# A change to a kernel

A Trainium2 kernel in Tile. Each change is traced through the code before it is run; then its result is given, and at the end why.

## The inputs

From the reference program:

~~~python
D_MODEL = 2048
BATCH = 1
SEQ = 256
DEPTH = 2
ALPHA = (2.0 * DEPTH) ** 0.25
BETA = (8.0 * DEPTH) ** -0.25
LN_EPS = 1e-5
HEAD_DIM = 64
N_HEADS = D_MODEL // HEAD_DIM
N_KV = N_HEADS // 8
GROUP = N_HEADS // N_KV
WINDOW = 128
BLOCK = 128
QKV_DIM = (N_HEADS + 2 * N_KV) * HEAD_DIM
POOL_WINDOWS = (2, 4, 8, 16)
N_POOL_GROUPS = len(POOL_WINDOWS)
POOL_GC = D_MODEL // N_POOL_GROUPS
N_KEYS = 128
N_EXPERTS = N_KEYS * N_KEYS
PEER_HEADS = 8
PEER_TOPK = 16
PEER_DK = 128
PEER_CHUNK = 128
N_ATTN_LAYERS = (DEPTH + 1) // 2
N_POOL_LAYERS = DEPTH // 2
kernel_name = "hybrid_swa_pool_peer_deepnorm"
_drawn_inputs = setup_inputs
def setup_inputs(seed: int = 0) -> dict:
    key = jax.random.key(seed)
    ks = jax.random.split(key, 14)
    f32 = jnp.float32
    x = jax.random.normal(ks[0], (BATCH, SEQ, D_MODEL), f32)
    w_qkv = jax.random.normal(ks[1], (N_ATTN_LAYERS, D_MODEL, QKV_DIM), f32) * D_MODEL ** -0.5
    col_scale = jnp.concatenate([jnp.ones(((N_HEADS + N_KV) * HEAD_DIM,), f32),
                                 jnp.full((N_KV * HEAD_DIM,), BETA, f32)])
    w_qkv = w_qkv * col_scale
    w_o = jax.random.normal(ks[2], (N_ATTN_LAYERS, N_HEADS * HEAD_DIM, D_MODEL), f32) * (
        (N_HEADS * HEAD_DIM) ** -0.5 * BETA)
    sinks = jax.random.normal(ks[3], (N_ATTN_LAYERS, N_HEADS), f32) * 0.5
    pool_w = jax.random.normal(ks[4], (N_POOL_LAYERS, N_POOL_GROUPS, POOL_GC, POOL_GC), f32) * (
        POOL_GC ** -0.5 * BETA)
    pool_scale = 1.0 + 0.02 * jax.random.normal(ks[5], (N_POOL_LAYERS, D_MODEL), f32)
    ln_gain = 1.0 + 0.02 * jax.random.normal(ks[6], (DEPTH, 2, D_MODEL), f32)
    ln_bias = 0.02 * jax.random.normal(ks[7], (DEPTH, 2, D_MODEL), f32)
    peer_w_query = jax.random.normal(ks[8], (DEPTH, D_MODEL, PEER_HEADS * 2 * PEER_DK), f32) * D_MODEL ** -0.5
    peer_sub_keys = jax.random.normal(ks[9], (DEPTH, PEER_HEADS, 2, N_KEYS, PEER_DK), f32) * PEER_DK ** -0.5
    peer_u = jax.random.normal(ks[10], (DEPTH, N_EXPERTS, D_MODEL), f32) * D_MODEL ** -0.5
    peer_v = jax.random.normal(ks[11], (DEPTH, N_EXPERTS, D_MODEL), f32) * (PEER_HEADS ** -0.5 * BETA)
    return {"x": x, "attn_w_qkv": w_qkv, "attn_w_o": w_o, "attn_sinks": sinks,
            "pool_w": pool_w, "pool_scale": pool_scale, "ln_gain": ln_gain, "ln_bias": ln_bias,
            "peer_w_query": peer_w_query, "peer_sub_keys": peer_sub_keys,
            "peer_u": peer_u, "peer_v": peer_v}
def setup_inputs(seed=0):
    import zlib
    import numpy as np
    out = dict(_drawn_inputs(seed))
    spreads = {}
    factors = {'attn_sinks': 6.853, 'pool_scale': 18.957}
    for name, (base, spread) in spreads.items():
        noise = np.random.default_rng([zlib.crc32(name.encode()), seed]).standard_normal(out[name].shape)
        drawn = base * np.exp(spread * noise) if base else spread * noise
        out[name] = __import__('jax').numpy.asarray(drawn.astype(out[name].dtype))
    for name, factor in factors.items():
        out[name] = (out[name] * factor).astype(out[name].dtype)
    return out
~~~

## The kernel

This version passes the check below. Parts that the changes do not touch are left out, as marked.

~~~python
import math
from contextlib import ExitStack
import numpy as np
import concourse.bass as bass
import concourse.tile as tile
from concourse import mybir
from concourse._compat import with_exitstack
F32 = mybir.dt.float32
BF = mybir.dt.bfloat16
F32R = mybir.dt.float32r
I32 = mybir.dt.int32
U32 = mybir.dt.uint32
AF = mybir.ActivationFunctionType
OP = mybir.AluOpType
AX = mybir.AxisListType
PSUM = bass.MemoryType.PSUM
D = 2048
T = 256
NCH = D // 128
# ... lines 20 to 22 left out
KEYS = 128
PH = 8
TOPK = 16
SLOTS = PH * TOPK
WINDOWS = (2, 4, 8, 16)
ALPHA = 4.0 ** 0.25
# ... lines 29 to 31 left out
GX = 512
GU = GX
GV = GX
NDU = (D - GU) // 128
NDV = D - GV
GBUFS = 7
# ... lines 38 to 49 stand in the diff
EXT_LEAD = 6
CATCH = 2
ACT_AT = 1
W_AT = 3
HOT_FROM = 4
HOT_PRE = 6
# ... lines 56 to 60 left out
def shape_constants():
# ... lines 62 to 70 left out
    src = np.arange(256)[:, None]
    t = np.arange(256)[None, :]
    for g, w in enumerate(WINDOWS):
        cnt = np.minimum(t + 1, w)
        m = np.where((src <= t) & (src > t - w), 1.0 / cnt, 0.0) - (src == t)
# ... lines 76 to 78 left out
def rows(ap, n, offset=0):
    return bass.AP(tensor=ap.tensor, offset=ap.offset + offset, ap=[[0, 128], [1, n]])
@with_exitstack
def trunk(ctx: ExitStack, tc: tile.TileContext, I, out):
    nc = tc.nc
    sync, act, dve, pool, pe = nc.sync, nc.scalar, nc.vector, nc.gpsimd, nc.tensor
    cst = ctx.enter_context(tc.tile_pool(name="cst", bufs=1))
    state = ctx.enter_context(tc.tile_pool(name="state", bufs=1))
    sm = ctx.enter_context(tc.tile_pool(name="sm", bufs=1))
    gp = ctx.enter_context(tc.tile_pool(name="gp", bufs=GBUFS))
    blk = ctx.enter_context(tc.tile_pool(name="blk", bufs=2))
    dd = ctx.enter_context(tc.tile_pool(name="dd", bufs=1))
    xrp = ctx.enter_context(tc.tile_pool(name="xrp", bufs=1))
    dram = ctx.enter_context(tc.tile_pool(name="dram", bufs=1, space=bass.MemoryType.DRAM))
    ps = ctx.enter_context(tc.tile_pool(name="ps", bufs=2, space=PSUM))
    ctx.enter_context(tc.manual_schedule())
    xg = [state.tile([128, GX], F32, name=f"xg{c}") for c in range(2)]
    xr = [None, None]
    x_dram = dram.tile([2, 128, D - GX], F32, name="x_dram")
    def xr_tiles():
        for c in range(2):
            xr[c] = xrp.tile([128, D - GX], F32, name=f"xr{c}", tag=f"xr{c}")
    def X(c, lo, hi):
        return xg[c][:, lo:hi] if hi <= GX else xr[c][:, lo - GX:hi - GX]
# ... lines 103 to 109 left out
    def ps_g(*shape):
        return ps.tile([128, *shape], F32, name="psg", tag="g", bufs=2)
    def ps_m(*shape):
        return ps.tile([128, *shape], F32, name="psm", tag="m", bufs=4)
    def ps_s(*shape):
        return ps.tile([128, *shape], F32, name="pss", tag="s", bufs=2)
    def d_tile(k, *shape, dt=F32):
        return dd.tile([128, *shape], dt, name=f"d{k}", tag=f"d{k}")
    def g_tile(*shape):
        return gp.tile([128, *shape], F32, name="gt", tag="g")
    ident = cst.tile([128, 128], F32, name="ident")
# ... lines 121 to 123 left out
    lnT = cst.tile([128, 2, 2, NCH], F32, name="lnT")
    identb = cst.tile([128, 128], BF, name="identb")
    def load_consts():
        C = I["consts"]
        act.dma_start(ident, C[:, C_ID:C_ID + 128])
        act.dma_start(iota, C[:, C_IO:C_IO + 128])
        act.dma_start(pidx, C[:, C_PI:C_PI + 1])
        act.dma_start(lnT.rearrange("p a b d -> p (a b d)"), I["ln_cols"])
        dve.tensor_copy(identb, ident)
        dve.tensor_scalar(npidx, pidx, -1.0, None, op0=OP.mult)
    def flat(t):
        return t.rearrange("p a b -> p (a b)")
    def ln_stats():
        return [sm.tile([128, 4, 6], F32, name=f"st{c}", tag=f"st{c}") for c in range(2)]
    def ln_scales(st):
        mv = sm.tile([128, 2, 2], F32, name="mv", tag="mv")
        for c in range(2):
            dve.bn_aggr(mv[:, c, :], st[c])
        v = sm.tile([128, 2], F32, name="v", tag="lnv")
        dve.tensor_scalar(v, mv[:, :, 1], EPS, None, op0=OP.add)
        r = sm.tile([128, 2], F32, name="r", tag="lnr")
        act.activation(r, v, AF.Sqrt)
        dve.reciprocal(r, r)
        q = sm.tile([128, 2], F32, name="q", tag="lnq")
        dve.tensor_tensor(q, r, r, op=OP.mult)
# ... lines 149 to 172 stand in the diff
        parts = []
# ... lines 174 to 179 stand in the diff
                    for c in range(2):
                        pe.transpose(pt[:, i, c * 128:(c + 1) * 128], X(c, (n + i) * 128, (n + i + 1) * 128), ident)
                for i in range(2):
                    if t is None:
                        u = gp.tile([128, 2, T], F32R, name="xq", tag="g")
                        hi, lo = u[:, 0], u[:, 1]
                    else:
                        hi, lo = t[:, 0, i], t[:, 1, i]
                    g, b = (lnT[:, l, k, n + i:n + i + 1] for k in range(2))
                    act.activation(hi, pt[:, i], AF.Identity, bias=b, scale=g)
                    dve.tensor_scalar(full[:, n + i], pt[:, i], g, b, op0=OP.mult, op1=OP.add)
                    dve.tensor_tensor(lo, full[:, n + i], hi.bitcast(F32), op=OP.subtract)
                    parts.append((hi, lo))
            return parts[d]
        def token_major(k):
            for c in range(2):
                xs = X(c, k * 512, (k + 1) * 512)
                for j, op in enumerate((OP.mult, OP.add)):
                    dve.tensor_tensor(xs, xs, rows_gb[:, j, k * 512:(k + 1) * 512], op=op)
        return chunk, token_major
    def gb_loader(l, s):
        tiles = {}
        def load(k):
            gb = [g_tile(512) for _ in range(2)]
            o = ((l * 2 + s) * D) + k * 512
            sync.dma_start(gb[0], rows(I["ln_gain"], 512, o))
            sync.dma_start(gb[1], rows(I["ln_bias"], 512, o))
            tiles[k] = gb
        def get(k):
            if k not in tiles:
                load(k)
            return tiles[k]
        get.load = load
        return get
    def residual(c, lo, hi, other):
        xs = X(c, lo, hi)
        dve.scalar_tensor_tensor(xs, xs, ALPHA, other, op0=OP.mult, op1=OP.add)
    def split(raw, hi, lo, eng):
        act.copy(hi, raw)
        eng.tensor_tensor(lo, raw, hi.bitcast(F32), op=OP.subtract)
        return hi, lo
    def part(pair, *sl):
        return pair[0][sl], pair[1][sl]
    def matmul3(o, a, b, start, stop):
        pe.matmul(o, a[0], b[0], start=start, stop=False, skip_group_check=True)
        pe.matmul(o, a[0], b[1], start=False, stop=False, skip_group_check=True)
        pe.matmul(o, a[1], b[0], start=False, stop=stop, skip_group_check=True)
    class Pieces:
        def __init__(self, n, fetch, ahead):
            self.n, self.fetch, self.ahead, self.raw, self.parts = n, fetch, ahead, [], []
        def load(self, upto):
            while len(self.raw) < min(upto, self.n):
                self.raw.append(self.fetch(len(self.raw)))
        def split(self, upto, eng):
            self.load(upto)
            while len(self.parts) < min(upto, self.n):
                k = len(self.parts)
                hi, lo = (blk.tile([128, SLOT], F32R, name=q, tag=q, bufs=3) for q in ("hi", "lo"))
                self.parts.append(split(self.raw[k], hi, lo, eng))
                self.load(k + self.ahead)
        def get(self, k, eng=dve):
            self.split(k + LEAD, eng)
            return self.parts[k]
    def weight_pieces(blocks):
        def fetch(k):
            slot = carve(8 * (k // 4 % NW), 4, 512)
            if k % 4 == 0:
                sync.dma_start(flat(slot), blocks[k // 4])
# ... lines 248 to 259 stand in the diff
            load_w(upto)
            while len(parts) < min(upto, len(order)):
# ... lines 262 to 288 stand in the diff
        vt = d_tile(1, 2, NKV * HD)
# ... lines 290 to 306 stand in the diff
        act.copy(vt, pv)
        for j in range(2):
            sync.dma_start(kT[64:128, 2 * j, :], kT[0:64, 2 * j, :])
            sync.dma_start(kT[0:64, 2 * j + 1, :], kT[64:128, 2 * j + 1, :])
        def attend(G, qT):
            S = [fr.tile([128, 8, 128 * (n + 1)], F32, name=f"s{n}", tag=f"s{n}") for n in range(2)]
            hold = {}
            def score(n, m0):
                nk = 128 * (n + 1)
                per = 512 // nk
                pq = [ps_s(per, nk) for _ in range(2)]
                for r in range(2):
                    for m in range(per):
                        pe.matmul(pq[r][:, m, :], qT[64 * r:64 * r + 64, m0 + m, n * 128:(n + 1) * 128],
                                  kT[64 * r:64 * r + 64, G, :nk], start=True, stop=True)
                for m in range(per):
                    for r in range(2):
# ... lines 324 to 346 stand in the diff
                return [(h0 + k // nb, k % nb) for k in range(4)]
            def turn(n, h0):
                pp = ps_s(512)
                for k, (h, b) in enumerate(blocks(n, h0)):
                    pe.transpose(pp[:, k * 128:(k + 1) * 128], S[n][:, h, b * 128:(b + 1) * 128], ident)
                pT = g_tile(4, 128)
                hold["n"] = hold.get("n", 0) + 1
                (act.copy if hold["n"] % 2 else dve.tensor_copy)(flat(pT), pp)
                hold[n, h0] = pT
            def value(n, h0):
                if h0 == 0:
                    hold["po", n] = ps_g(4, 128)
                po = hold["po", n]
                for k, (h, b) in enumerate(blocks(n, h0)):
                    m, r = divmod(h, 2)
                    pe.matmul(po[64 * r:64 * r + 64, m, :], vt[:, b, G * HD:(G + 1) * HD], hold[n, h0][:, k, :],
                              start=b == 0, stop=b == n)
                if h0 + 4 // (n + 1) == 8:
                    cols = (slice(None), slice(4 * G, 4 * G + 4), slice(n * 128, (n + 1) * 128))
                    hi = oT[0][cols]
# ... lines 367 to 376 stand in the diff
                for f, *args in todo.pop(0):
                    f(*args)
        todo = []
        for G in range(NKV):
            pq = [ps_m(2, T) for _ in range(2)]
            for d in range(NCH):
                w = next_w(8 + 8 * G + d // 2)
                xc = part(xs[d // 4], slice(None), d % 4)
                for m in range(4):
# ... lines 386 to 409 stand in the diff
        sync.dma_start(flat(wb), I["consts"][:, C_WB:C_END])
        ws.load(8)
        scs = carve(86, 4, 512)
        sync.dma_start(flat(scs), rows(I["pool_scale"], D))
        st = ln_stats()
        reach = 128 + max(WINDOWS)
        def mix(g):
            pair = []
            for h in range(2):
                pm = ps_s(2, T)
                for i in range(2):
                    d = 4 * g + 2 * h + i
                    pe.matmul(pm[:, i, :reach], X(0, d * 128, (d + 1) * 128), wb[:, g, :reach], start=i == 0,
                              stop=False, skip_group_check=True)
                    pe.matmul(pm[:, i, 128:], X(1, d * 128, (d + 1) * 128), wb[:, g, 256:], start=False,
                              stop=True, skip_group_check=True)
                t = d_tile(2 * (g % 2) + h, 2, 2, T, dt=F32R)
                split(pm, t[:, 0], t[:, 1], dve)
                pair.append(t)
            return pair
        nxt = mix(0)
        for g in range(4):
# ... lines 432 to 434 left out
            py = [ps_m(512) for c in range(2)]
# ... lines 436 to 446 left out
    def peer(l, chunk, token_major, ws, w0):
        ut, vt = I[f"ug{l}"], I[f"vg{l}"]
        def pair(name, dt=F32):
            return [sm.tile([128, SLOTS], dt, name=f"{name}{c}", tag=f"{name}{c}") for c in range(2)]
        gate, hg = pair("gate"), pair("hg")
        ij = [sm.tile([128, 2, SLOTS], F32, name=f"ij{c}", tag=f"ij{c}") for c in range(2)]
        bests = [h.rearrange("p (h k) -> p h k", h=PH) for h in pair("best")]
        jb, ei = pair("jb", BF), pair("ei", I32)
        iT, jT, hT = (sm.tile([128, T], F32, name=n, tag=n) for n in ("iT", "jT", "hT"))
        aT = hT
        def small(shape, name, dt=F32, bufs=2):
            return sm.tile([128, *shape], dt, name=name, tag=name, bufs=bufs)
# ... lines 459 to 468 left out
        issued = []
        used = [0]
        acc = [None]
        def issue(most=AHEAD):
            for _ in range(min(most, routed[0] - len(issued), used[0] + AHEAD - len(issued))):
                kind, c, s = queue[len(issued)]
                issued.append(gather(ut, GU, c, s) if kind == "u" else gather(vt, GV, c, s))
        def gathers(upto):
            while used[0] < min(upto, routed[0]):
                n = used[0]
                issue()
                kind, c, s = queue[n]
                t = issued[n]
                if kind == "u":
                    dve.scalar_tensor_tensor(t, t, 1.0, xg[c][:, :GU], op0=OP.mult, op1=OP.mult,
                                             accum_out=hg[c][:, s:s + 1])
                else:
                    if s == 0:
                        two = d_tile(c, 2, GV)
                        acc[0][c] = [two[:, 0], two[:, 1]]
                    a = acc[0][c][s % 2]
                    w = gate[c][:, s:s + 1]
                    if s == 0:
                        act.activation(a, xg[c][:, :GV], AF.Copy, scale=ALPHA)
                    if s == 1:
                        dve.tensor_scalar(a, t, w, None, op0=OP.mult)
                    else:
                        dve.scalar_tensor_tensor(a, t, w, a, op0=OP.mult, op1=OP.add)
                used[0] = n + 1
            issue()
        keys = carve(92, 16, KEYS)
        def top16(items):
            for b, k, src, scr in items:
                dve.max(b[:, 0:8], src)
            for b, k, src, scr in items:
# ... lines 504 to 509 stand in the diff
                dve.max_index(k[:, 8:16], b[:, 8:16], scr)
        def route_scores(G, q2):
            sc = [ps_s(4, KEYS) for c in range(2)]
            for c in range(2):
                for m in range(4):
                    pe.matmul(sc[c][:, m, :], q2[:, m, c * 128:(c + 1) * 128], keys[:, 4 * G + m, :], start=True,
                              stop=True)
# ... lines 517 to 524 stand in the diff
            sv = [r[c][0].rearrange("p (m k) -> p m k", m=4) for c in both]
            si = [r[c][1].bitcast(U32).rearrange("p (m k) -> p m k", m=4) for c in both]
            sif = [r[c][2].rearrange("p (w u k) -> p w u k", w=2, u=2) for c in both]
            pos = [r[c][3][:, :2 * TOPK].bitcast(U32).rearrange("p (u k) -> p u k", u=2) for c in both]
            ab = [r[c][4].bitcast(U32).rearrange("p (w u k) -> p w u k", w=2, u=2) for c in both]
            abf = [r[c][5].rearrange("p (m k) -> p m k", m=4) for c in both]
            s2 = [carve(112 + 2 * c, 4, KEYS) for c in both]
            cand = [carve(116 + 2 * c, 2 * TOPK, TOPK).rearrange("p (u a) b -> p u a b", u=2) for c in both]
# ... lines 533 to 548 stand in the diff
                dve.tensor_scalar(ab[c][:, 1], pos[c], 15, None, op0=OP.bitwise_and)
                dve.tensor_copy(abf[c], ab[c].rearrange("p w u k -> p (w u) k"))
                dve.tensor_tensor(oh[c], abf[c][:, :, :, None].to_broadcast(wide),
                                  iota[:, None, None, :TOPK].to_broadcast(wide), op=OP.is_equal)
# ... lines 553 to 568 stand in the diff
            dve.tensor_tensor(g, g, den[:, :, None].to_broadcast([128, PH, TOPK]), op=OP.mult)
        raws = []
        def raw_tiles():
            raws[:] = [xrp.tile([128, 3, SLOT], F32, name=f"raw{c}", tag=f"xr{c}") for c in range(2)]
        def table_pieces(tab, n, source):
            def fetch(k):
                t = raws[k % 2][:, k // 2 % 3, :]
                sync.dma_start(t, source(tab, k))
                return t
            return Pieces(n, fetch, RAWS)
# ... lines 579 to 593 stand in the diff
                xc = chunk(d)
                w = ws.get(w0 + NCH * G + d, pool)
                if G == 0 and d == 3:
                    sync.dma_start(flat(keys), I["keysT"][l])
                for m in range(4):
                    matmul3(pq[m // 2][:, m % 2, :], part(w, slice(None), slice(m * 128, (m + 1) * 128)), xc,
# ... lines 600 to 605 stand in the diff
                for c in range(2):
                    sync.dma_start(x_dram[c], xr[c])
                raw_tiles()
                u_pieces.load(RAWS)
# ... lines 610 to 625 stand in the diff
            dve.tensor_copy(jb[c], ij[c][:, 1, :])
        n0 = used[0]
# ... lines 628 to 640 stand in the diff
            pj = ps_s(4, 128)
            for u in range(4):
                pe.matmul(pj[:, u, :], identb[:, tt + u:tt + u + 1].to_broadcast([128, 128]), jb[c],
                          start=True, stop=True)
            oj = blk.tile([128, 4, 128], F32, name="oj", tag=("hi", "lo")[t0 // 4 % 2], bufs=3)
            act.activation(oj, pj, AF.Abs, bias=npidx)
            if unfinished:
                ext_r(unfinished.pop())
            unfinished.append(oj)
            return oj
        unfinished = []
        def ext_r(oj):
            act.activation(oj, oj, AF.Relu, bias=1.0, scale=-1.0)
        def ext_b(t0, oj):
            pm = ps_m(4, 128)
            for u in range(4):
                pe.matmul(pm[:, u, :], oj[:, u, :], HA[:, :, t0 + u], start=True, stop=True)
            for u in range(4):
                t = t0 + u
                jk = small((128,), "jk", BF, bufs=4)
                dve.scalar_tensor_tensor(jk, iota, iT[:, t:t + 1], pm[:, u, :], op0=OP.is_equal, op1=OP.mult,
                                         accum_out=hT[:, t:t + 1])
        def activate(c):
            pt = ps_s(128)
            pe.transpose(pt, hT[:, c * 128:(c + 1) * 128], ident)
            dve.tensor_tensor(hg[c], hg[c], pt, op=OP.add)
            act.activation(hg[c], hg[c], AF.Gelu)
        def weights(c):
            dve.tensor_tensor(gate[c], gate[c], hg[c], op=OP.mult)
            pt = ps_s(128)
# ... lines 671 to 709 left out
        n0 = used[0]
# ... lines 711 to 735 left out
        for _ in range(EXT_LEAD - 2):
            ext()
        def hots(upto):
            while len(o) < min(upto, n_grp):
                k = len(o)
                who = HOT_A if k < half else HOT_B
                o[k] = hot(k, "D" + who[k % len(who)])
# ... lines 743 to 756 left out
                place(4 * (k - 1), done)
            if k + WEIGH_AHEAD < n_grp:
                weigh(k + WEIGH_AHEAD, o[k + WEIGH_AHEAD][1])
            hots(k + 1 + HOT_AHEAD)
            catch_up(CATCH)
        place(T - 4, pa)
# ... lines 763 to 800 stand in the diff
        layer_norm(st, gb, after=store if l == 1 else None)
    with tc.tile_pool(name="fr", bufs=1) as fr:
        xr_tiles()
        st = attention(fr)
    HA = ctx.enter_context(tc.tile_pool(name="big", bufs=1)).tile([128, 128, T], F32, name="HA")
    arena[0] = HA.rearrange("p i t -> p (i t)")
    ws = weight_pieces([I["wq"][0, g, :, p * 2048:(p + 1) * 2048] for g in range(4) for p in range(4)])
    ws.load(8)
    peer(0, *mixer_norm(0, st), ws, 0)
    ws = weight_pieces([I["wpool"][g] for g in range(4)] +
                       [I["wq"][1, g, :, p * 2048:(p + 1) * 2048] for g in range(4) for p in range(4)])
    st = pooling(ws)
    peer(1, *mixer_norm(1, st), ws, 16)
def lay_out(inputs):
# ... lines 815 to 818 left out
    xs = a["x"][0]
    w = a["attn_w_qkv"][0]
    r = {
        "consts": shape_constants(),
        "x": xs,
        "xT": xs.T.reshape(NCH, 128, T).transpose(1, 0, 2).reshape(128, -1),
        "wqkv": pack(np.concatenate([w[:, D:], w[:, :D]], axis=1)),
        "wo": pack(a["attn_w_o"][0]),
# ... lines 827 to 843 left out
def kernel(**inputs):
# ... lines 845 to 848 left out
    I = {k: nc.dram_tensor(f"in_{k}", v.shape, mybir.dt.from_np(v.dtype), kind="ExternalInput").ap()
# ... lines 850 to 855 left out
~~~

## The check

Each version is built for the chip and then run in the instruction-level simulator with its race detector on. The run must end, and the outputs must be finite and agree with the reference within bounds. A version can fail by a data race, a semaphore race, a deadlock, NaN or inf, wrong values, a read of memory that it has not written, or a refusal by the build. The simulator fills memory that was never written with NaN and refuses most reads of bytes that still belong to an earlier tile. Tile gives a tile its slot at its first write; tiles of one tag take their slots in the order in which the code first writes them, while other ready work may be reordered; a deadlock over slots is found when the kernel is built. The race detector takes semaphore waits and drains, with what follows from them, as order. Queue order serves between TensorE's matmuls and transposes, except in the row-tile case below; on another engine it does not order a compute instruction's write after an earlier compute instruction's read, whatever the distance. It also counts as data races, when nothing orders them, two engines on one PSUM bank and 32-partition quadrant, reads included; two matmuls from different row tiles of one tiling mode into one bank and quadrant; and two Pool instructions in which different Q7 cores both read or both write the same 16 partitions, the cores being counted from each operand's start partition. A wait on an engine's compute instruction covers its earlier compute instructions. Most reads of SBUF or PSUM bytes last written under another tensor's name are refused, padding included.

## Change 1, to the kernel above

~~~diff
--- before.py
+++ after.py
@@ -38,12 +38,19 @@
 SLOT = 512
 NW = 8
 Q_RAWS = 24
-QGATHER = 0
-QMID = 0
 AHEAD = 6
 RAWS = 6
-PRE = 10
+PRE = 16
+PRE_SOLO = 3
+PRE_WAIT = 0
+PRE_A = "P"
+PRE_B = "PPD"
+ROUTE_AT = 1
 LEAD = 3
+V_TAIL = 3
+V_LAST = 120
+W_DVE = {0, 2, 4, 6}
+W_ALT = 52
 ULATE = 0
 HOT_AHEAD = 5
 EXT_AHEAD = 3
@@ -149,24 +156,24 @@
         dve.tensor_tensor(q, q, v, op=OP.mult)
         dve.tensor_scalar(q, q, -0.5, 1.5, op0=OP.mult, op1=OP.add)
         dve.tensor_tensor(r, r, q, op=OP.mult)
-        return mv[:, :, 0], r
+        mr = sm.tile([128, 1], F32, name="mr", tag="mr")
+        dve.tensor_scalar(mr, mv[:, 1, 0:1], r[:, 1:2], -1.0, op0=OP.mult, op1=OP.mult)
+        return mv[:, :, 0], r, mr
     def layer_norm(st, gb, after=None):
-        m, r = ln_scales(st)
+        m, r, mr = ln_scales(st)
         for k in range(4):
             g_t, b_t = gb(k)
-            for c in range(2):
-                xs = X(c, k * 512, (k + 1) * 512)
-                dve.scalar_tensor_tensor(xs, xs, m[:, c:c + 1], g_t, op0=OP.subtract, op1=OP.mult)
-                dve.scalar_tensor_tensor(xs, xs, r[:, c:c + 1], b_t, op0=OP.mult, op1=OP.add)
+            x0, x1 = (X(c, k * 512, (k + 1) * 512) for c in range(2))
+            act.activation(x1, x1, AF.Identity, bias=mr, scale=r[:, 1:2])
+            dve.scalar_tensor_tensor(x0, x0, m[:, 0:1], g_t, op0=OP.subtract, op1=OP.mult)
+            dve.tensor_tensor(x1, x1, g_t, op=OP.mult)
+            dve.scalar_tensor_tensor(x0, x0, r[:, 0:1], b_t, op0=OP.mult, op1=OP.add)
+            pool.tensor_tensor(x1, x1, b_t, op=OP.add)
             if after:
                 after(k)
     def mixer_norm(l, st):
-        m, r = ln_scales(st)
+        m, r, mr = ln_scales(st)
         rows_gb = carve(112, 2, D)
-        for k in range(4):
-            for c in range(2):
-                xs = X(c, k * 512, (k + 1) * 512)
-                dve.tensor_scalar(xs, xs, m[:, c:c + 1], r[:, c:c + 1], op0=OP.subtract, op1=OP.mult)
         sync.dma_start(rows_gb[:, 0], rows(I["ln_gain"], D, l * 2 * D))
         sync.dma_start(rows_gb[:, 1], rows(I["ln_bias"], D, l * 2 * D))
         full = carve(64, NCH, T)
@@ -174,6 +181,10 @@
         def chunk(d, ahead=2):
             while len(parts) <= min(d + ahead, NCH - 1):
                 n = len(parts)
+                if n % 4 == 0:
+                    x0, x1 = (X(c, n * 128, (n + 4) * 128) for c in range(2))
+                    dve.tensor_scalar(x0, x0, m[:, 0:1], r[:, 0:1], op0=OP.subtract, op1=OP.mult)
+                    act.activation(x1, x1, AF.Identity, bias=mr, scale=r[:, 1:2])
                 pt = ps_g(2, T)
                 t = None if n < GX // 128 else d_tile((n - GX // 128) // 2, 2, 2, T, dt=F32R)
                 for i in range(2):
@@ -248,12 +259,14 @@
             return slot[:, k % 4]
         return Pieces(4 * len(blocks), fetch, Q_RAWS)
     def attention(fr):
-        order = [("wqkv", g, p) for g in range(5) for p in range(8)] + [("wo", k, p) for k in range(4) for p in range(8)]
+        wo_order = [(k, p) for ps in (range(6), range(6, 8)) for k in range(2) for p in ps]
+        wo_order += [(k, p) for k in range(2, 4) for p in range(8)]
+        order = [("wqkv", g, p) for g in range(5) for p in range(8)] + [("wo", k, p) for k, p in wo_order]
         loaded, parts = [], []
         def load_w(upto):
             while len(loaded) < min(upto, len(order)):
                 name, g, p = order[len(loaded)]
-                raw = fr.tile([128, 2, 512], F32, name="wr", tag="wr", bufs=3)
+                raw = fr.tile([128, 2, 512], F32, name="wr", tag="wr", bufs=4)
                 sync.dma_start(flat(raw), I[name][g, :, p * 1024:(p + 1) * 1024])
                 loaded.append(raw)
         def split_w(upto):
@@ -262,27 +275,25 @@
                 k = len(parts)
                 hi = fr.tile([128, 2, 512], F32R, name="wh", tag="wh", bufs=4)
                 lo = fr.tile([128, 2, 512], F32R, name="wl", tag="wl", bufs=4)
-                parts.append(split(loaded[k], hi, lo, pool if k % 2 else dve))
-                load_w(len(parts) + 2)
+                parts.append(split(loaded[k], hi, lo, dve if k in W_DVE or k >= W_ALT and k % 2 else pool))
+                load_w(len(parts) + 3)
         def next_w(n):
             split_w(n + 3)
             return parts[n]
-        xs = []
-        for p in range(4):
-            raw = d_tile(p, 4, T)
-            sync.dma_start(flat(raw), I["xT"][:, p * 1024:(p + 1) * 1024])
-            load_w(p + 1)
-            xh, xl = (fr.tile([128, 4, T], F32R, name=f"x{k}{p}") for k in "hl")
-            xs.append(split(raw, xh, xl, dve))
-            split_w(p + 1)
+        xs = [tuple(fr.tile([128, 4, T], F32R, name=f"x{k}{p}") for k in "hl") for p in range(4)]
+        raw = [d_tile(p, 4, T) for p in range(4)]
+        halves = [(0, 0, 2), (0, 2, 4), (1, 0, 4), (2, 0, 4), (3, 0, 4)]
+        for n, (p, lo, hi) in enumerate(halves):
+            sync.dma_start(flat(raw[p][:, lo:hi]), I["xT"][:, (4 * p + lo) * T:(4 * p + hi) * T])
+            load_w((1, 2, 4, 4, 4)[n])
+        for n, (p, lo, hi) in enumerate(halves):
+            split(raw[p][:, lo:hi], xs[p][0][:, lo:hi], xs[p][1][:, lo:hi], dve)
+            split_w(min(n + 1, 4))
         load_consts()
         misc = d_tile(4, 256 + 2 * NH)
         nd, sink, sink8 = misc[:, :256], misc[:, 256:256 + NH], misc[:, 256 + NH:256 + 2 * NH]
         act.dma_start(nd, I["consts"][:, C_ND:C_ND + 256])
         act.dma_start(sink, rows(I["sinks"], NH))
-        for c in range(2):
-            act.dma_start(xg[c], I["x"][c * 128:(c + 1) * 128, :GX])
-            act.dma_start(xr[c], I["x"][c * 128:(c + 1) * 128, GX:])
         dve.tensor_scalar(sink8, sink, 8.0, None, op0=OP.mult)
         oT = tuple(fr.tile([128, NCH, T], F32R, name=f"o{k}") for k in "hl")
         kT = d_tile(0, NKV, T)
@@ -290,17 +301,16 @@
         pk = ps_m(2, T)
         pv = ps_m(2, T)
         for d in range(NCH):
-            if True:
-                p, i = divmod(d, 4)
-                s, e = d == 0, d == NCH - 1
-                w = next_w(d // 2)
-                xc = part(xs[p], slice(None), i)
-                for j in range(2):
-                    matmul3(pk[:, j, :], part(w, slice(None), d % 2, slice(j * 128, (j + 1) * 128)), xc,
-                            s and j == 0, e)
-                for c in range(2):
-                    matmul3(pv[:, c, :], part(xs[p], slice(None), i, slice(c * 128, (c + 1) * 128)),
-                            part(w, slice(None), d % 2, slice(256, 512)), s and c == 0, e)
+            p, i = divmod(d, 4)
+            s, e = d == 0, d == NCH - 1
+            w = next_w(d // 2)
+            xc = part(xs[p], slice(None), i)
+            for j in range(2):
+                matmul3(pk[:, j, :], part(w, slice(None), d % 2, slice(j * 128, (j + 1) * 128)), xc,
+                        s and j == 0, e)
+            for c in range(2):
+                matmul3(pv[:, c, :], part(xs[p], slice(None), i, slice(c * 128, (c + 1) * 128)),
+                        part(w, slice(None), d % 2, slice(256, 512)), s and c == 0, e)
         for j in range(2):
             act.copy(kT[0:64, 2 * j, :], pk[0:64, j, :])
             act.copy(kT[64:128, 2 * j + 1, :], pk[64:128, j, :])
@@ -324,23 +334,26 @@
                         h = 2 * (m0 + m) + r
                         dve.scalar_tensor_tensor(S[n][:, h, :], nd[:, 256 - nk:], 8.0 * SLOPES[8 * G + h],
                                                  pq[r][:, m, :], op0=OP.mult, op1=OP.add)
-            def soft(n):
-                s = S[n]
-                mx, nm, den, se = (sm.tile([128, 8], F32, name=k, tag=k, bufs=2) for k in ("mx", "nm", "den", "se"))
-                dve.tensor_reduce(mx, s, axis=AX.X, op=OP.max)
-                dve.tensor_tensor(mx, mx, sink8[:, 8 * G:8 * G + 8], op=OP.max)
-                dve.tensor_scalar(nm, mx, -0.125, None, op0=OP.mult)
-                dve.tensor_tensor(se, sink[:, 8 * G:8 * G + 8], nm, op=OP.add)
-                for h in range(8):
+            def soft(n, h0):
+                s, hs = S[n], slice(h0, h0 + 4)
+                if h0 == 0:
+                    hold[n] = [sm.tile([128, 8], F32, name=k, tag=k, bufs=2) for k in ("mx", "nm", "den", "se")]
+                mx, nm, den, se = hold[n]
+                hq = slice(8 * G + h0, 8 * G + h0 + 4)
+                dve.tensor_reduce(mx[:, hs], s[:, hs], axis=AX.X, op=OP.max)
+                dve.tensor_tensor(mx[:, hs], mx[:, hs], sink8[:, hq], op=OP.max)
+                dve.tensor_scalar(nm[:, hs], mx[:, hs], -0.125, None, op0=OP.mult)
+                dve.tensor_tensor(se[:, hs], sink[:, hq], nm[:, hs], op=OP.add)
+                for h in range(h0, h0 + 4):
                     act.activation(s[:, h, :], s[:, h, :], AF.Exp, bias=nm[:, h:h + 1], scale=0.125,
                                    accum_out=den[:, h:h + 1])
-                act.activation(se, se, AF.Exp)
-                hold["den", n] = den, se
-            def norm(n):
-                den, se = hold["den", n]
-                dve.tensor_tensor(den, den, se, op=OP.add)
-                dve.reciprocal(den, den)
-                for h in range(8):
+                act.activation(se[:, hs], se[:, hs], AF.Exp)
+            def norm(n, h0):
+                hs = slice(h0, h0 + 4)
+                _, _, den, se = hold[n]
+                dve.tensor_tensor(den[:, hs], den[:, hs], se[:, hs], op=OP.add)
+                dve.reciprocal(den[:, hs], den[:, hs])
+                for h in range(h0, h0 + 4):
                     dve.tensor_scalar(S[n][:, h, :], S[n][:, h, :], den[:, h:h + 1], None, op0=OP.mult)
             def blocks(n, h0):
                 nb = n + 1
@@ -367,10 +380,10 @@
                     act.copy(hi, po)
                     dve.tensor_tensor(oT[1][cols], po, hi.bitcast(F32), op=OP.subtract)
             return [
-                [(score, 0, 0)], [(soft, 0), (score, 1, 0)], [(score, 1, 2)], [(soft, 1)], [],
-                [(norm, 0)], [], [(turn, 0, 0)], [(turn, 0, 4), (norm, 1)], [(value, 0, 0)],
-                [(value, 0, 4), (turn, 1, 0)], [(turn, 1, 2)], [(value, 1, 0), (turn, 1, 4)],
-                [(value, 1, 2), (turn, 1, 6)], [(value, 1, 4)], [(value, 1, 6)],
+                [(score, 0, 0)], [(soft, 0, 0)], [(score, 1, 0)], [(soft, 0, 4)], [(score, 1, 2)],
+                [(soft, 1, 0), (norm, 0, 0)], [(norm, 0, 4)], [(turn, 0, 0), (soft, 1, 4)], [(turn, 0, 4)],
+                [(norm, 1, 0), (value, 0, 0)], [(value, 0, 4), (turn, 1, 0)], [(turn, 1, 2), (norm, 1, 4)],
+                [(value, 1, 0)], [(turn, 1, 4), (value, 1, 2)], [(turn, 1, 6), (value, 1, 4)], [(value, 1, 6)],
             ]
         def step(todo, n=1):
             for _ in range(min(n, len(todo))):
@@ -386,24 +399,30 @@
                     matmul3(pq[m // 2][:, m % 2, :], part(w, slice(None), d % 2, slice(m * 128, (m + 1) * 128)), xc,
                             d == 0 and m % 2 == 0, d == NCH - 1)
                 step(todo)
+            if G < 2:
+                act.dma_start(xg[G], I["x"][G * 128:(G + 1) * 128, :GX])
+                act.dma_start(xr[G], I["x"][G * 128:(G + 1) * 128, GX:])
             qT = d_tile(2 + G % 2, 4, T)
             for h in range(2):
                 act.copy(qT[:, 2 * h:2 * h + 2, :], pq[h])
             todo = attend(G, qT)
         st = ln_stats()
-        for k in range(4):
-            py = [ps_m(512) for _ in range(2)]
-            for d in range(NCH):
-                if k == 0 and d == 12:
-                    step(todo, 16)
-                w = next_w(40 + 8 * k + d // 2)
+        py = {}
+        for n, (k, p) in enumerate(wo_order):
+            if k not in py:
+                py[k] = [ps_m(512) for _ in range(2)]
+            if p == 6:
+                step(todo, len(todo))
+            w = next_w(40 + n)
+            for d in (2 * p, 2 * p + 1):
                 for c in range(2):
-                    matmul3(py[c], part(oT, slice(None), d, slice(c * 128, (c + 1) * 128)), part(w, slice(None), d % 2),
-                            d == 0, d == NCH - 1)
+                    matmul3(py[k][c], part(oT, slice(None), d, slice(c * 128, (c + 1) * 128)),
+                            part(w, slice(None), d % 2), d == 0, d == NCH - 1)
                 step(todo)
-            for c in range(2):
-                residual(c, k * 512, (k + 1) * 512, py[c])
-                dve.bn_stats(st[c][:, k, :], X(c, k * 512, (k + 1) * 512))
+            if p == 7:
+                for c in range(2):
+                    residual(c, k * 512, (k + 1) * 512, py[k][c])
+                    dve.bn_stats(st[c][:, k, :], X(c, k * 512, (k + 1) * 512))
         return st
     def pooling(ws):
         wb = carve(80, 4, 384)
@@ -504,6 +523,7 @@
                 dve.max_index(k[:, 0:8], b[:, 0:8], src)
             for b, k, src, scr in items:
                 dve.match_replace(scr, b[:, 0:8], src, NEG)
+            yield
             for b, k, src, scr in items:
                 dve.max(b[:, 8:16], scr)
             for b, k, src, scr in items:
@@ -517,8 +537,6 @@
             return sc
         def route(G, sc):
             both = range(2)
-            def more(n):
-                gathers(used[0] + n)
             hs = slice(2 * G * TOPK, (2 * G + 2) * TOPK)
             r = [[arena[0][:, 108 * 256 + (6 * c + k) * 64:108 * 256 + (6 * c + k + 1) * 64] for k in range(6)]
                  for c in both]
@@ -533,16 +551,17 @@
             c2 = [s2[c].rearrange("p (u a) b -> p u (a b)", u=2) for c in both]
             oh = [carve(120 + 4 * c, 4 * TOPK, TOPK).rearrange("p (m k) s -> p m k s", m=4) for c in both]
             for c in both:
-                top16([(sv[c][:, m, :], si[c][:, m, :], sc[c][:, m, :], s2[c][:, m, :]) for m in range(4)])
+                yield from top16([(sv[c][:, m, :], si[c][:, m, :], sc[c][:, m, :], s2[c][:, m, :]) for m in range(4)])
                 v = sv[c].rearrange("p (u w) k -> p u w k", w=2)
                 for u in range(2):
                     dve.tensor_tensor(cand[c][:, u], v[:, u, 0, :, None].to_broadcast([128, TOPK, TOPK]),
                                       v[:, u, 1, None, :].to_broadcast([128, TOPK, TOPK]), op=OP.add)
                 dve.tensor_copy(sif[c], si[c].rearrange("p (u w) k -> p w u k", w=2))
-                more(QMID)
+                yield
             for c in both:
                 best = bests[c][:, 2 * G:2 * G + 2, :]
-                top16([(best[:, u, :], pos[c][:, u, :], flat(cand[c][:, u]), c2[c][:, u, :]) for u in range(2)])
+                yield from top16([(best[:, u, :], pos[c][:, u, :], flat(cand[c][:, u]), c2[c][:, u, :]) for u in range(2)])
+                yield
             wide = [128, 4, TOPK, TOPK]
             for c in both:
                 dve.tensor_scalar(ab[c][:, 0], pos[c], 4, None, op0=OP.logical_shift_right)
@@ -553,16 +572,19 @@
                 dve.tensor_tensor(oh[c], oh[c],
                                   sif[c].rearrange("p w u s -> p (w u) s")[:, :, None, :].to_broadcast(wide),
                                   op=OP.mult)
-            more(QGATHER)
+                yield
             for c in both:
                 dve.tensor_reduce(ij[c][:, :, hs], oh[c].rearrange("p (w u) k s -> p w (u k) s", w=2), axis=AX.X,
                                   op=OP.add)
+                yield
                 dve.scalar_tensor_tensor(ei[c][:, hs], ij[c][:, 0, hs], float(KEYS), ij[c][:, 1, hs], op0=OP.mult,
                                          op1=OP.add)
-        def gates(c):
+        def gate_exp(c):
             g = gate[c].rearrange("p (h k) -> p h k", h=PH)
             dve.tensor_tensor(g, bests[c], bests[c][:, :, 0:1].to_broadcast([128, PH, TOPK]), op=OP.subtract)
             act.activation(g, g, AF.Exp)
+        def gate_norm(c):
+            g = gate[c].rearrange("p (h k) -> p h k", h=PH)
             den = small((PH,), "gden")
             dve.tensor_reduce(den, g, axis=AX.X, op=OP.add)
             dve.reciprocal(den, den)
@@ -579,15 +601,16 @@
         cut = NDU // 4
         u_pieces = table_pieces(I[f"ud{l}"], 128 * cut,
                                 lambda tab, k: tab[k // cut, :, k % cut * 512:(k % cut + 1) * 512])
-        def u_block(i, eng=dve):
+        def u_block(i, engs="D"):
             ph = ps_m(T)
             for j in range(cut):
-                w = u_pieces.get(cut * i + j, eng)
+                w = u_pieces.get(cut * i + j, pool if engs[j % len(engs)] == "P" else dve)
                 for d in range(4):
                     matmul3(ph, part(w, slice(None), slice(d * 128, (d + 1) * 128)), chunk(GX // 128 + 4 * j + d),
                             j + d == 0, 4 * j + d == NDU - 1)
             act.copy(HA[:, i, :], ph)
         prev = None
+        ws.split(w0 + LEAD, pool)
         for G in range(4):
             pq = [ps_m(2, T) for _ in range(2)]
             for d in range(NCH):
@@ -600,6 +623,9 @@
                             d == 0 and m % 2 == 0, d == NCH - 1)
                 if G == 0 and d >= 12:
                     token_major(d - 12)
+                if G > 0 and d == ROUTE_AT:
+                    for _ in route(G - 1, route_scores(G - 1, prev)):
+                        pass
                 if G == 3 and d > NCH - LEAD:
                     u_pieces.split(d - NCH + LEAD, pool)
             if G == 0:
@@ -610,16 +636,21 @@
             q2 = carve(100 + 4 * (G % 2), 4, T)
             for h in range(2):
                 act.copy(q2[:, 2 * h:2 * h + 2, :], pq[h])
-            if G > 0:
-                route(G - 1, route_scores(G - 1, prev))
             prev = q2
         sc = route_scores(3, prev)
         routed[0] = 64
+        rest = route(3, sc)
         for i in range(PRE):
-            u_block(i, pool)
-            if i >= 2:
-                issue(1)
-        route(3, sc)
+            u_block(i, PRE_A if i < PRE_SOLO else PRE_B)
+            if i >= PRE_SOLO:
+                if len(issued) < AHEAD:
+                    issue(1)
+                else:
+                    gathers(used[0] + 1)
+                if i >= PRE_SOLO + PRE_WAIT:
+                    next(rest, None)
+        for _ in rest:
+            pass
         routed[0] = n_u
         issue()
         for c in range(2):
@@ -628,13 +659,16 @@
         todo = n_u - n0 - ULATE
         for i in range(PRE, 128):
             u_block(i)
-            if i == PRE + 8:
-                for c in range(2):
-                    gates(c)
-                    for src, dst in ((ij[c][:, 0, :], iT), (ij[c][:, 1, :], jT)):
-                        pt = ps_g(128)
-                        pe.transpose(pt, src, ident)
-                        act.copy(dst[:, c * 128:(c + 1) * 128], pt)
+            if i in (PRE + 4, PRE + 5):
+                gate_exp(i - PRE - 4)
+            elif i in (PRE + 6, PRE + 7):
+                gate_norm(i - PRE - 6)
+            elif i in (PRE + 8, PRE + 9):
+                c = i - PRE - 8
+                for k, dst in enumerate((iT, jT)):
+                    pt = ps_g(128)
+                    pe.transpose(pt, ij[c][:, k, :], ident)
+                    act.copy(dst[:, c * 128:(c + 1) * 128], pt)
             gathers(n0 + todo * (i + 1 - PRE) // (128 - PRE))
         def ext_a(t0):
             c, tt = divmod(t0, 128)
@@ -763,38 +797,55 @@
         routed[0] = len(queue)
         issue()
         n_cut = NDV // 512
-        v_pieces = table_pieces(I[f"vd{l}"], 128 * n_cut,
-                                lambda tab, k: tab[k // n_cut * 128:(k // n_cut + 1) * 128,
-                                                   k % n_cut * 512:(k % n_cut + 1) * 512])
+        tail = 128 - V_TAIL
+        order = [(i, j) for i in range(tail) for j in range(n_cut)]
+        order += [(i, j) for j in range(n_cut) for i in range(tail, 128)]
+        def v_piece(tab, k):
+            i, j = order[k]
+            return tab[i * 128:(i + 1) * 128, j * 512:(j + 1) * 512]
+        v_pieces = table_pieces(I[f"vd{l}"], len(order), v_piece)
         pf = [[ps_m(512), ps_m(512), ps_s(512)] for c in range(2)]
         raw_tiles()
-        ahl = d_tile(5, 2, 2, T, dt=F32R)
+        ahl = [d_tile(5, 2, 2, T, dt=F32R)]
+        ahl += [d_tile(2 + k, 2, 2, T, dt=F32R) for k in range(V_TAIL // 2 - 1 + V_TAIL % 2)]
+        a_parts = {}
         def a_split(i):
-            return split(HA[:, i, :], ahl[:, i % 2, 0], ahl[:, i % 2, 1], dve)
+            if i < 128 and i not in a_parts:
+                t = ahl[max(0, i - tail) // 2]
+                a_parts[i] = split(HA[:, i, :], t[:, i % 2, 0], t[:, i % 2, 1], dve)
         n0 = used[0]
         todo = len(queue) - n0
-        a_cur = a_split(0)
-        for i in range(128):
-            a_nxt = a_split(i + 1) if i < 127 else None
-            for j in range(n_cut):
-                w = v_pieces.get(n_cut * i + j)
+        x_old, st = {}, ln_stats()
+        def total(j):
+            for c in range(2):
+                xs = X(c, GV + 512 * j, GV + 512 * j + 512)
+                dve.scalar_tensor_tensor(xs, x_old[c, j], ALPHA, pf[c][j], op0=OP.mult, op1=OP.add)
+                dve.bn_stats(st[c][:, 1 + j, :], xs)
+        a_split(0)
+        for k, (i, j) in enumerate(order):
+            w = v_pieces.get(k)
+            if j == 0:
+                a_split(i + 1)
+            for c in range(2):
+                matmul3(pf[c][j], part(a_parts[i], slice(None), slice(c * 128, (c + 1) * 128)), w, i == 0, i == 127)
+            if k < n_cut * V_LAST and j == n_cut - 1:
+                gathers(n0 + todo * (i + 1) // V_LAST)
+            if k == n_cut * V_LAST + 2:
                 for c in range(2):
-                    matmul3(pf[c][j], part(a_cur, slice(None), slice(c * 128, (c + 1) * 128)), w, i == 0, i == 127)
-            a_cur = a_nxt
-            gathers(n0 + todo * (i + 1) // 128)
-        xr_tiles()
-        for c in range(2):
-            sync.dma_start(xr[c], x_dram[c])
+                    dve.tensor_tensor(xg[c][:, :GV], acc[0][c][0], acc[0][c][1], op=OP.add)
+                    dve.bn_stats(st[c][:, 0, :], xg[c])
+                for q in range(n_cut):
+                    for c in range(2):
+                        x_old[c, q] = g_tile(512)
+                        sync.dma_start(x_old[c, q], x_dram[c][:, 512 * q:512 * q + 512])
+            if k == len(order) - LEAD - 1:
+                xr_tiles()
+                for q in range(n_cut - 1):
+                    total(q)
         gb = gb_loader(l, 1)
         gb.load(0)
         gb.load(1)
-        st = ln_stats()
-        for c in range(2):
-            for j in range(n_cut):
-                residual(c, GV + 512 * j, GV + 512 * j + 512, pf[c][j])
-            dve.tensor_tensor(xg[c][:, :GV], acc[0][c][0], acc[0][c][1], op=OP.add)
-            for k in range(4):
-                dve.bn_stats(st[c][:, k, :], X(c, k * 512, (k + 1) * 512))
+        total(n_cut - 1)
         def store(k):
             for c in range(2):
                 act.dma_start(out[c * 128:(c + 1) * 128, k * 512:(k + 1) * 512], X(c, k * 512, (k + 1) * 512))
~~~

### Trace

1. The hunks in order.
   - Constants: PRE 10 to 16, new V_TAIL=3, V_LAST=120, W_DVE, W_ALT.
   - Norms: new tile `mr`, and half of the normalising moves to ACT and Pool.
   - `chunk`: X is normalised per four chunks.
   - Attention weights: new `wo_order`, `wr` bufs 4, split engines, and the first input piece loaded in halves.
   - K/V loop: de-indented.
   - `soft`/`norm`: by halves of four heads, with a new 16-entry list. `xg`/`xr` loads move to G=0,1.
   - Output projection: walks `wo_order`.
   - `top16`/`route`: become generators. Gates are split in two. Route(G-1) runs at d=1.
   - U loop: PRE blocks alternate engines and interleave route(3).
   - V loop: new `order`, tiles d5 and d2, `x_old` in tag g, and early `xr_tiles()` with `total`.

2. `mr` comes from `dve.tensor_scalar(mr, mv[:, 1, 0:1], r[:, 1:2], -1.0, ...)`, which is -mean*r. ACT computes func(scale*in+bias), so x1 becomes (x-m)*r. The x1 path then multiplies by g on DVE and adds b on Pool, all in SBUF, which the Trainium skill's PSUM page does not forbid to Pool. The algebra equals the old form. Tile supplies the semaphores.

3. In `chunk`, n=0,4,8,12 normalise columns 0, 512, 1024 and 1536 before their transposes. `token_major(0)` comes at G=0, d=12. By then `chunk(12)` has built parts to 14, so all four normalisations are emitted. Closed.

4. Attention weights. Does `wr` still fit? Fr holds wr 16, wh 16, wl 16, x 32, oT 32 and S 12 KiB, which is 124 KiB. HA later takes 128 KiB after fr closes, so the peak does not rise. Four raw loads fill four slots. After split 0, `load_w(4)` adds nothing; after split 1, `load_w(5)` reuses slot 0, whose reads are emitted. `next_w(n)` keeps n..n+2 live in four slots. Closed.

5. Attention list. score(0,0) fills eight heads of S0. score(1,0) fills heads 0-3 of S1 and score(1,2) heads 4-7. soft(1,0) and norm(1,0) precede turn(1,0) and turn(1,2). soft(1,4) and norm(1,4) precede turn(1,4). Sixteen entries drain over sixteen d. In `hold`, keys 0, 1 and "n" are distinct. Closed.

6. Output projection. Trips n=0..11 use p<=5, thus d<=11, heads of G 0..2. At n=12, p=6 drains `todo` before oT[12..15] is read. py[0] and py[1] take the four m buffers, and py[2] starts after both are evacuated in the code. Weight index 40+n matches `order`. `xg[G]`, `xr[G]` are loaded at G=0,1, before `residual`. Closed.

7. Route. Route(0) at G=1, d=1 writes arena from row 108, after `token_major(3)` at G=0, d=15 has read rows 112-127. q2(G-1) at 100+4*((G-1)%2) is not overwritten before its scores. Route(3) works in rows 108-127 while u_block writes HA rows 0..15. Thirteen `next` calls are followed by a full drain before routed rises to n_u. The queue order is left out; the routed bound of 64 is unchanged. Gates finish at block 23, and the transposes of ij follow the drain. Closed.

8. V operands. tail=125 and order has 375+9=384 entries. a_split puts 125 in d5 half 1, 126 in d5 half 0, and 127 in d2 half 1. All three stay live for the tail. 124's matmuls precede the rewrite of half 0. Start is i==0 and stop i==127 for each j. Closed.

9. V gathers and g slots. At i=119 the target is n0+todo, so all accumulations are done by k=359. At k=362 acc is summed into xg, and six `x_old` tiles take six of seven g slots. The two gb loads need four: total(0) and total(1) free four and one is spare. x_dram was stored before raw_tiles in G=0. Stats slots 0 and 1+j cover all four. Closed.

10. Early `xr_tiles()`. The raw pieces live in `raws[k % 2][:, k // 2 % 3, :]`, tiles of tags xr0 and xr1 in pool xrp with bufs=1. `xr_tiles()` opens new tiles of the same tags. Has every raw piece been read by then? The condition is `k == len(order) - LEAD - 1`, k=380. `get(380)` calls `split(383)`, and `while len(self.parts) < min(upto, self.n)` leaves parts 0..382. Piece 383 is not split.

11. Piece 383 lies in raws[1], tag xr1, third index 383//2%3=2. It was fetched after split 378. Its readers, `act.copy(hi, raw)` and `eng.tensor_tensor(lo, raw, ...)` on DVE, are emitted at `get(381)`.
   At k=380, after the matmuls, total(0) runs c=0 then c=1. For c=0, xr0's raw pieces end at 382, already split, so xr[0] gets its slot. For c=1, `dve.scalar_tensor_tensor(xs, x_old[c, j], ...)` is the first write of the new xr[1]. Its slot needs the release of raws[1], and that release depends on all accessors, the DVE subtraction for piece 383 included.

12. Can something else break the wait? If DVE keeps the code's order, total(0), c=1, waits for a release that a later DVE instruction must produce: a cycle. If ready work may pass, the split of 383 is ready: its hi/lo slots come from piece 380, whose matmuls precede. It could then go first. But the kernel enters `tc.manual_schedule()`, and its hand-interleaved order on each engine suggests that code order is kept. Its definition is not printed, so this stays the uncertain point. Had the switch come at k=381, `split(384)` would already have emitted the last reads.

13. Would it be a stale read instead? The old tile is not released before its last accessor, so the new tile cannot overwrite it; the outcome would be a slot cycle found at build.

14. Weighing: steps 2 to 9 close. The one fault is the first write of xr[1] at k=380 ahead of the last read of raws[1] for piece 383. With one buffer and code order on DVE this gives a deadlock over slots at build; only reordering past the blocked write would save it. The forecast is a deadlock.

Verdict before the run: it deadlocks (chance of passing: 36 in 100).

### Result

The version deadlocked.

~~~text
DeadlockException: Deadlock detected!
Tile xr1_20262 (needed by I-20265, InstTensorScalarPtr from kernel.py::822) is waiting for a slot of tag 'xr1' (without tag= or offset=, a tile's tag is its name) of pool 'xrp' (bufs=1); all of that tag's slots are held by raw1_14522.
Tile gt_20297 (needed by I-20299, InstDMACopy from kernel.py::216) is waiting for a slot of tag 'g' of pool 'gp' (bufs=7); all of that tag's slots are held by gt_20045, gt_20047, gt_20049, gt_20051, gt_20053, gt_20293, gt_20294.
If the tiles on a line above must be live at the same time, raise bufs= for their tag or give some of them another tag.
  line 903, in kernel: with tile.TileContext(nc) as tc:
~~~

## Trying a fix

Steps 10 to 12 already found it: the message has `xr1_20262`, first written by `total(0)` at k=380, waiting for `raw1_14522`, which piece 383 still has to read. `gt_20297` waits behind the `x_old` tiles that the blocked totals would free. The switch must follow `split(384)`, so it moves to k=381.

~~~diff
--- before.py
+++ after.py
@@ -839,5 +839,5 @@
                         x_old[c, q] = g_tile(512)
                         sync.dma_start(x_old[c, q], x_dram[c][:, 512 * q:512 * q + 512])
-            if k == len(order) - LEAD - 1:
+            if k == len(order) - LEAD:
                 xr_tiles()
                 for q in range(n_cut - 1):
~~~

At k=381 `get` calls `split(384)`, so piece 383 is read before `xr_tiles()`, and its hi and lo slots come from piece 380, whose matmuls are already emitted. The accumulators for j=0 and j=1 closed at k=377 and k=380. `total(0)` and `total(1)` then free four g slots beside the spare one, enough for four gain and bias tiles. The remaining risk is a fault elsewhere in this large change that the deadlock hid. Chance of passing: 86 in 100.

The patched version passed the check.

The run confirms that with the switch at k=381 the build gets past the slots and the whole version passes; the patched version was not run on a chip. The patch cures the fault and keeps the early totals inside the loop, one trip later. By the same count, putting `xr_tiles()` and the totals after the loop should also remove the cycle; that was not run.

## Why change 1 failed

The rule is that a tile's slot is freed only after all its accessors, as Tile's releases depend on them. That a later ready read did not pass the blocked write follows from the message, in the context of `tc.manual_schedule()`. Before the change `xr_tiles()` stood after the whole V loop, so every raw piece had been split before the new tiles were written.

On a chip. The build stops while the instructions are being ordered, so no program exists and nothing reaches a chip.

The trace in hindsight. The cause was reached; steps 10 and 11 decided it, and their counts hold. One step is false: step 3 says `chunk(12)` "has built parts to 14", but each trip appends two, so parts reach 15; its conclusion stands. Step 6 is also wrong in one detail: `step(todo)` runs twice a trip, so the sixteen entries are gone after n=7 and the call at n=12 finds `todo` empty; `oT[12..15]` is still written before it is read. The result settles step 12's doubt: the split of piece 383 did not rescue the blocked write. Step 12 guessed at the effect of `tc.manual_schedule()`. Step 7 rested partly on the left-out queue order. Step 9's count of `g` slots assumed that both early `total` calls complete, which the deadlock prevented and the patched version allows.

To carry over. When a new tile needs a slot that an older tile of its tag still holds, find the older tile's last access, for each tag separately, and check that this access does not wait, on its engine or through another instruction, for the new tile's first write. Here both were on DVE, and placing the first write after the last read in the code removed the cycle.
